# A change to a kernel

A Trainium2 kernel in Tile. Each change is traced through the code before it is run; then its result is given, and at the end why.

## The inputs

From the reference program:

~~~python
D_MODEL = 2048
BATCH = 1
SEQ = 512
DEPTH = 1
PLE_DIM = 256
A_HEADS = 16
A_KV_GROUPS = 4
A_REP = A_HEADS // A_KV_GROUPS
HEAD_DIM = 64
A_WIDTH = A_HEADS * HEAD_DIM
A_KV_WIDTH = A_KV_GROUPS * HEAD_DIM
CMP_LEN = 32
CMP_STRIDE = 16
CMP_RATIO = CMP_LEN // CMP_STRIDE
SEL_BLOCK = 64
SEL_TOP_N = 16
WINDOW = 512
Q_BLOCK = 128
FORCE_BONUS = 1000.0
B_WIDTH = D_MODEL // 2
B_GROUPS = 8
B_GROUP_DIM = B_WIDTH // B_GROUPS
B_CHUNK = 128
N_BRANCHES = 2
NEG = -1e30
EPS = 1e-6
IN_SPLITS = [A_WIDTH,
             6 * A_KV_WIDTH,
             3 * A_HEADS,
             A_WIDTH,
             2 * B_WIDTH,
             B_WIDTH,
             N_BRANCHES * D_MODEL]
IN_WIDTH = int(sum(IN_SPLITS))
SPLIT_IDX = [int(c) for c in np.cumsum(IN_SPLITS)[:-1]]
kernel_name = "hybrid_nsa_gmlp_gated_block"
_drawn_inputs = setup_inputs
def setup_inputs(seed: int = 0) -> dict:
    key = jax.random.key(seed)
    ks = jax.random.split(key, 24)
    f32 = jnp.float32
    nrm = lambda k, shape, sc: jax.random.normal(k, shape, f32) * sc
    L = DEPTH
    return {
        "x": nrm(ks[0], (BATCH, SEQ, D_MODEL), 1.0),
        "p": nrm(ks[1], (DEPTH, BATCH, SEQ, PLE_DIM), 1.0),
        "norm_g": 1.0 + nrm(ks[2], (L, D_MODEL), 0.05),
        "w_in": nrm(ks[3], (L, D_MODEL, IN_WIDTH), D_MODEL ** -0.5),
        "cmp_pe_k": nrm(ks[4], (L, CMP_LEN, HEAD_DIM), 0.1),
        "cmp_w1_k": nrm(ks[5], (L, CMP_LEN, HEAD_DIM, HEAD_DIM), (CMP_LEN * HEAD_DIM) ** -0.5),
        "cmp_w2_k": nrm(ks[6], (L, HEAD_DIM, HEAD_DIM), HEAD_DIM ** -0.5),
        "cmp_pe_v": nrm(ks[7], (L, CMP_LEN, HEAD_DIM), 0.1),
        "cmp_w1_v": nrm(ks[8], (L, CMP_LEN, HEAD_DIM, HEAD_DIM), (CMP_LEN * HEAD_DIM) ** -0.5),
        "cmp_w2_v": nrm(ks[9], (L, HEAD_DIM, HEAD_DIM), HEAD_DIM ** -0.5),
        "ln_v_g": 1.0 + nrm(ks[10], (L, B_WIDTH), 0.05),
        "ln_v_b": nrm(ks[11], (L, B_WIDTH), 0.02),
        "sgu_w": nrm(ks[12], (L, B_GROUPS, B_CHUNK, B_CHUNK), B_CHUNK ** -0.5),
        "sgu_b": 1.0 + nrm(ks[13], (L, B_GROUPS, B_CHUNK), 0.05),
        "w_up_a": nrm(ks[14], (L, A_WIDTH, D_MODEL), A_WIDTH ** -0.5),
        "w_up_b": nrm(ks[15], (L, B_WIDTH, D_MODEL), B_WIDTH ** -0.5),
        "w_out": nrm(ks[16], (L, D_MODEL, D_MODEL), D_MODEL ** -0.5),
        "w_ple": nrm(ks[17], (L, PLE_DIM, D_MODEL), PLE_DIM ** -0.5),
        "w_ple_gate": nrm(ks[18], (L, D_MODEL, D_MODEL), D_MODEL ** -0.5),
        "final_g": 1.0 + nrm(ks[19], (D_MODEL,), 0.05),
    }
def setup_inputs(seed=0):
    import zlib
    import numpy as np
    out = dict(_drawn_inputs(seed))
    spreads = {}
    factors = {'norm_g': 2.693,
     'cmp_pe_k': 8.0,
     'cmp_w1_k': 4.451,
     'cmp_w2_k': 4.421,
     'cmp_pe_v': 21.044,
     'ln_v_g': 8.0,
     'ln_v_b': 33.621,
     'sgu_b': 6.026}
    for name, (base, spread) in spreads.items():
        noise = np.random.default_rng([zlib.crc32(name.encode()), seed]).standard_normal(out[name].shape)
        drawn = base * np.exp(spread * noise) if base else spread * noise
        out[name] = __import__('jax').numpy.asarray(drawn.astype(out[name].dtype))
    for name, factor in factors.items():
        out[name] = (out[name] * factor).astype(out[name].dtype)
    return out
~~~

## The kernel

This version passes the check below.

~~~python
import math
from collections import deque
from contextlib import ExitStack
import numpy as np
import concourse.bass as bass
import concourse.tile as tile
from concourse import mybir
from concourse._compat import with_exitstack
from concourse.masks import make_identity
F32 = mybir.dt.float32
F32R = mybir.dt.float32r
BF16 = mybir.dt.bfloat16
AF = mybir.ActivationFunctionType
ALU = mybir.AluOpType
AX = mybir.AxisListType
PSUM = bass.MemoryType.PSUM
P = 128
S = 512
D = 2048
TT = S // P
KT = D // P
HEADS = 16
GROUPS = 4
HD = 64
NCMP = 32
EPS = 1e-6
MASKED = -3.0e32
C_Q, C_KV, C_G, C_ZA, C_UV, C_ZB, C_M = 0, 1024, 2560, 2608, 3632, 5680, 6704
SLOPE = [float(v) for v in np.power(
    np.float32(2.0), -8.0 * np.arange(1, HEADS + 1, dtype=np.float32) / HEADS).astype(np.float32)]
class Job:
    def __init__(self, name, kind, w, c0, cols, kt, act, evac, banks=None, tail=0):
        self.name, self.kind, self.w, self.c0, self.cols, self.kt = name, kind, w, c0, cols, kt
        self.act, self.evac, self.banks, self.tail = act, evac, banks, tail
        self.per_sub = max(1, 512 // cols)
        self.per_load = 2 * self.per_sub
@with_exitstack
def kernel_body(ctx: ExitStack, tc: tile.TileContext, x, p, norm_g, w_in,
                      pe_k, w1_k, w2_k, pe_v, w1_v, w2_v, ln_g, ln_b, sgu_w, sgu_b,
                      w_up_a, w_up_b, w_out, w_ple, w_ple_gate, final_g, out):
    nc = tc.nc
    x, out = x[0], out[0]
    p = p[0, 0]
    norm_g, w_in, ln_g, ln_b, sgu_w, sgu_b = norm_g[0], w_in[0], ln_g[0], ln_b[0], sgu_w[0], sgu_b[0]
    pe_k, w1_k, w2_k, pe_v, w1_v, w2_v = pe_k[0], w1_k[0], w2_k[0], pe_v[0], w1_v[0], w2_v[0]
    w_up_a, w_up_b, w_out, w_ple, w_ple_gate = w_up_a[0], w_up_b[0], w_out[0], w_ple[0], w_ple_gate[0]
    ctx.enter_context(tc.manual_schedule())
    const = ctx.enter_context(tc.tile_pool(name="const", bufs=1))
    stream = ctx.enter_context(tc.tile_pool(name="stream", bufs=3))
    acts = ctx.enter_context(tc.tile_pool(name="acts", bufs=1))
    psum = ctx.enter_context(tc.tile_pool(name="psum", bufs=2, space=PSUM))
    def bank(kind, name):
        return psum.tile([P, 512], F32, tag=kind, name=name)
    ident = const.tile([P, P], F32, name="ident")
    make_identity(nc, ident)
    eps_t = const.tile([P, 1], F32, name="eps_t")
    nc.gpsimd.memset(eps_t, EPS)
    warm = const.tile([P, 1], F32, name="warm")
    nc.scalar.activation(warm, eps_t, AF.Sqrt)
    ph_act = ExitStack()
    actp = ph_act.enter_context(tc.tile_pool(name="actp", bufs=1, side="right"))
    act_h = actp.tile([P, KT, S], F32R, name="act_h")
    act_l = actp.tile([P, KT, S], F32R, name="act_l")
    ob_h = acts.tile([P, 8, S], F32R, name="ob_h")
    ob_l = acts.tile([P, 8, S], F32R, name="ob_l")
    deferred = []
    def flush():
        todo = list(deferred)
        deferred.clear()
        for f in todo:
            f()
    def high(hi, src, scale=None):
        if scale is None:
            nc.scalar.copy(hi, src)
        else:
            nc.scalar.mul(hi, src, scale)
    def low(hi, lo, src, scale=None):
        if scale is None:
            nc.vector.tensor_tensor(out=lo, in0=src, in1=hi.bitcast(F32), op=ALU.subtract)
        else:
            nc.vector.scalar_tensor_tensor(out=lo, in0=src, scalar=scale, in1=hi.bitcast(F32),
                                           op0=ALU.mult, op1=ALU.subtract)
    def split(hi, lo, src, scale=None, later=False):
        high(hi, src, scale)
        if later:
            deferred.append(lambda: low(hi, lo, src, scale))
        else:
            low(hi, lo, src, scale)
    jobs, subs, loads = [], [], []
    background = deque()
    def add_job(job):
        first = 0
        while first < job.kt:
            n = min(job.per_load, job.kt - first)
            loads.append((job, first, n))
            for k in range(first, first + n, job.per_sub):
                subs.append((job, k, min(job.per_sub, first + n - k), len(loads) - 1))
            first += n
        jobs.append(job)
    raw, parts = {}, {}
    state = {"loads": 0, "high": 0, "low": 0}
    def load_to(i):
        while state["loads"] <= min(i, len(loads) - 1):
            job, k0, n = loads[state["loads"]]
            t = stream.tile([P, n, job.cols], F32, tag="raw", name="raw")
            nc.sync.dma_start(t, job.w[k0 * P:(k0 + n) * P, job.c0:job.c0 + job.cols]
                              .rearrange("(k p) c -> p k c", p=P))
            raw[state["loads"]] = (t, k0)
            state["loads"] += 1
    def split_to(i):
        while state["high"] <= min(i + 1, len(subs) - 1):
            job, k, n, li = subs[state["high"]]
            load_to(li + 1)
            t, k0 = raw[li]
            if k >= job.kt - job.tail:
                hi = f_tiles["th"][:, k - job.kt + job.tail:][:, :n]
            else:
                hi = stream.tile([P, n, job.cols], F32R, tag="hi", name="hi", bufs=4)
            src = t[:, k - k0:k - k0 + n]
            high(hi, src)
            parts[state["high"]] = [hi, None, src]
            state["high"] += 1
        while state["low"] <= min(i, len(subs) - 1):
            job, k, n, li = subs[state["low"]]
            pt = parts[state["low"]]
            if k >= job.kt - job.tail:
                pt[1] = f_tiles["tl"][:, k - job.kt + job.tail:][:, :n]
            else:
                pt[1] = stream.tile([P, n, job.cols], F32R, tag="lo", name="lo")
            low(*pt)
            state["low"] += 1
    done = set()
    def gemm():
        si = 0
        for job in jobs:
            if job.kind == "T":
                ps = bank("g", "ps_" + job.name)
            else:
                ps = [bank(b, f"ps_{job.name}{t}") for t, b in enumerate(job.banks)]
            k = 0
            while k < job.kt - job.tail:
                flush()
                split_to(si + 2 + (k if job.tail else 0))
                for _ in range(2):
                    if background:
                        background.popleft()()
                n = subs[si][2]
                hi, lo, _ = parts.pop(si)
                for j in range(n):
                    ah, al = job.act(k)
                    st, sp = k == 0, k == job.kt - 1
                    if job.kind == "T":
                        nc.tensor.matmul(ps, hi[:, j], ah, start=st, stop=False)
                        nc.tensor.matmul(ps, hi[:, j], al, start=False, stop=False)
                        nc.tensor.matmul(ps, lo[:, j], ah, start=False, stop=sp)
                        yield
                    else:
                        for t in range(TT):
                            o, sl = ps[t][:, :job.cols], slice(t * P, t * P + P)
                            nc.tensor.matmul(o, ah[:, sl], hi[:, j], start=st, stop=False)
                            nc.tensor.matmul(o, ah[:, sl], lo[:, j], start=False, stop=False)
                            nc.tensor.matmul(o, al[:, sl], hi[:, j], start=False, stop=sp)
                            if t < TT - 1:
                                yield
                        if not sp:
                            yield
                    k += 1
                si += 1
            if job.tail:
                split_to(si + job.tail - 1)
                wt = [parts.pop(si + i) for i in range(job.tail)]
                si += job.tail
                for t in range(TT):
                    sl = slice(t * P, t * P + P)
                    for i, (hi, lo, _) in enumerate(wt):
                        ah, al = job.act(k + i)
                        nc.tensor.matmul(ps[t], ah[:, sl], hi[:, 0], start=False, stop=False)
                        nc.tensor.matmul(ps[t], ah[:, sl], lo[:, 0], start=False, stop=False)
                        nc.tensor.matmul(ps[t], al[:, sl], hi[:, 0], start=False, stop=i == job.tail - 1)
                        yield
                    job.evac(ps, t)
            else:
                job.evac(ps)
            done.add(job.name)
            yield
    run = None
    def fill(n):
        for _ in range(n):
            if next(run, None) is None and False:
                return
    def finish(name):
        while name not in done:
            next(run)
        flush()
    ph_ab = ExitStack()
    mid = ph_ab.enter_context(tc.tile_pool(name="mid", bufs=1))
    ph_o = ExitStack()
    o32 = None
    def h_act(k):
        return act_h[:, k], act_l[:, k]
    vt = mid.tile([P, 2, TT, GROUPS, 2 * HD], F32R, name="vt")
    gates = mid.tile([P, TT, 48], F32, name="gates")
    kc_h = mid.tile([P, GROUPS, NCMP], F32R, name="kc_h")
    kc_l = mid.tile([P, GROUPS, NCMP], F32R, name="kc_l")
    vc = mid.tile([P, GROUPS, HD], F32, name="vc")
    def kk(b, g):
        return g * 2 + b
    def evac_k(b, a):
        def f(ps):
            g0, g1 = kk(b, 2 * a), kk(b, 2 * a + 1)
            lo_r, up_r = slice(0, 64), slice(64, 128)
            for dst, srow, g in ((lo_r, lo_r, g0), (up_r, up_r, g1), (up_r, lo_r, g0), (lo_r, up_r, g1)):
                nc.scalar.copy(ob_h[dst, g], ps[srow])
            for dst, srow, g in ((lo_r, lo_r, g0), (up_r, up_r, g1), (up_r, lo_r, g0), (lo_r, up_r, g1)):
                nc.vector.tensor_tensor(out=ob_l[dst, g], in0=ps[srow], in1=ob_h[srow, g].bitcast(F32),
                                        op=ALU.subtract)
        return f
    def evac_v(b):
        def f(ps):
            for t in range(TT):
                src = ps[t][:, :256].rearrange("p (g d) -> p g d", g=GROUPS)
                split(vt[:, b, t, :, 0:HD], vt[:, b, t, :, HD:], src)
                if b == 1:
                    nc.scalar.activation(gates[:, t], ps[t][:, 256:304], AF.Tanh, scale=0.5)
                    nc.vector.tensor_scalar(out=gates[:, t], in0=gates[:, t], scalar1=1.0, scalar2=0.5,
                                            op0=ALU.add, op1=ALU.mult)
        return f
    qs = {}
    def evac_q(ft):
        def f(ps):
            for hh in range(2):
                h = 2 * ft + hh
                sc = 0.125 / SLOPE[h]
                q = mid.tile([P, S], F32R, tag="qs", name=f"qs{h}", bufs=6)
                a = slice(64 * hh, 64 * hh + 64)
                b = slice(64 - 64 * hh, 128 - 64 * hh)
                split(q[a], q[b], ps[a], sc, later=True)
                qs[h] = q
        return f
    half_done = set()
    tmp_pool = {}
    def put_o(ft, sl, t):
        if (ft, sl.start) in half_done:
            nc.gpsimd.tensor_tensor(out=o32[:, ft, sl], in0=o32[:, ft, sl], in1=t, op=ALU.mult)
        else:
            nc.gpsimd.tensor_copy(o32[:, ft, sl], t)
            half_done.add((ft, sl.start))
    def evac_za(ft):
        def f(ps):
            t = tmp_pool["p"].tile([P, S], F32, tag="zt", name="zt", bufs=tmp_pool["n"])
            nc.scalar.activation(t, ps, AF.Tanh, scale=0.5)
            def gate():
                nc.vector.scalar_tensor_tensor(out=t, in0=t, scalar=1.0, in1=ps, op0=ALU.add, op1=ALU.mult)
                for sl in (slice(256, 512), slice(0, 256)):
                    put_o(ft, sl, t[:, sl])
            deferred.append(gate)
        return f
    xs, ys = ("g", "g", "s", "s"), ("t", "t", "o", "o")
    vs_b, vw_b = ("t", "t", "s", "s"), ("o", "o", "t", "t")
    tok = {}
    def evac_c(which, a):
        def f(ps):
            t = tok[which]
            g0, g1 = 2 * a, 2 * a + 1
            nc.scalar.copy(t[0:64, g0, 1:513], ps[0:64])
            nc.vector.tensor_copy(t[64:128, g1, 0:512], ps[64:128])
            nc.scalar.copy(t[64:128, g0, 0:512], ps[0:64])
            nc.vector.tensor_copy(t[0:64, g1, 1:513], ps[64:128])
        return f
    for a in range(2):
        add_job(Job(f"kc{a}", "T", w_in, C_KV + 128 * a, 128, KT, h_act, evac_c("k", a)))
    for a in range(2):
        add_job(Job(f"vc{a}", "T", w_in, C_KV + 256 + 128 * a, 128, KT, h_act, evac_c("v", a)))
    for b, c in ((0, 512), (1, 1024)):
        for a in range(2):
            add_job(Job(f"k{b}{a}", "T", w_in, C_KV + c + 128 * a, 128, KT, h_act, evac_k(b, a)))
    add_job(Job("vs", "N", w_in, C_KV + 768, 256, KT, h_act, evac_v(0), vs_b))
    add_job(Job("vw", "N", w_in, C_KV + 1280, 304, KT, h_act, evac_v(1), vw_b))
    def q_job(ft):
        add_job(Job(f"q{ft}", "T", w_in, C_Q + 128 * ft, 128, KT, h_act, evac_q(ft)))
    def z_job(ft):
        add_job(Job(f"za{ft}", "T", w_in, C_ZA + 128 * ft, 128, KT, h_act, evac_za(ft)))
    for s in "q0 q1 z0 q2 q3 z1 z2 q4 q5 z3 q6 q7 z4 z5 z6 z7".split():
        (q_job if s[0] == "q" else z_job)(int(s[1]))
    phase_b_units = 16 * 14
    c_tiles = {}
    def evac_vn(c):
        def f(ps):
            vn, st = c_tiles["vn"], c_tiles["st"]
            for t in range(TT):
                nc.scalar.activation(vn[:, t, 512 * c:512 * c + 512], ps[t], AF.Gelu_apprx_tanh)
                nc.vector.bn_stats(st[:, t, c], vn[:, t, 512 * c:512 * c + 512])
        return f
    def evac_u(ft):
        def f(ps):
            nc.scalar.activation(c_tiles["uz"][:, ft], ps, AF.Gelu_apprx_tanh)
        return f
    def evac_zb(ft):
        def f(ps):
            uz = c_tiles["uz"]
            t = tmp_pool["p"].tile([P, S], F32, tag="zt", name="zt", bufs=tmp_pool["n"])
            nc.scalar.activation(t, ps, AF.Tanh, scale=0.5)
            nc.vector.scalar_tensor_tensor(out=t, in0=t, scalar=1.0, in1=ps, op0=ALU.add, op1=ALU.mult)
            nc.vector.tensor_tensor(out=t, in0=t, in1=uz[:, ft], op=ALU.mult)
            split(ob_h[:, ft], ob_l[:, ft], t, 0.5)
        return f
    for c in range(2):
        add_job(Job(f"vn{c}", "N", w_in, C_UV + 1024 + 512 * c, 512, KT, h_act, evac_vn(c), (vs_b, vw_b)[c]))
    for ft in range(8):
        add_job(Job(f"u{ft}", "T", w_in, C_UV + 128 * ft, 128, KT, h_act, evac_u(ft)))
    for ft in range(8):
        add_job(Job(f"zb{ft}", "T", w_in, C_ZB + 128 * ft, 128, KT, h_act, evac_zb(ft)))
    oa = {}
    def oa_act(k):
        return oa["h"][:, k], oa["l"][:, k]
    def ob_act(k):
        return ob_h[:, k], ob_l[:, k]
    merge_tiles = {}
    def evac_gate(f, n):
        def e(ps):
            t = tmp_pool["p"].tile([P, S], F32, tag=f"sig{n}", name=f"sig{n}")
            nc.scalar.activation(t, ps, AF.Tanh, scale=0.5)
            merge_tiles[n] = t
            if f == KT - 1 and n == 1:
                for i in range(KT - 1):
                    background.append(merged_split(i))
        return e
    split_done = set()
    def merged_split(f):
        def e():
            split(act_h[:, f], act_l[:, f], merge_tiles["m"][:, f], 0.5)
            split_done.add(f)
            if len(split_done) == KT:
                for tt in range(TT):
                    nc.gpsimd.dma_start(x2[:, tt], x[tt * P:tt * P + P])
        return e
    def evac_up(f, n):
        def e(ps):
            t = merge_tiles[n]
            nc.vector.scalar_tensor_tensor(out=t, in0=t, scalar=1.0, in1=ps, op0=ALU.add, op1=ALU.mult)
            if n == 1:
                nc.gpsimd.tensor_tensor(out=merge_tiles["m"][:, f], in0=merge_tiles[0], in1=t, op=ALU.add)
                if f == KT - 1:
                    background.append(merged_split(f))
        return e
    for f in range(KT):
        add_job(Job(f"ma{f}", "T", w_in, C_M + 128 * f, 128, KT, h_act, evac_gate(f, 0)))
        add_job(Job(f"mb{f}", "T", w_in, C_M + D + 128 * f, 128, KT, h_act, evac_gate(f, 1)))
        add_job(Job(f"ua{f}", "T", w_up_a, 128 * f, 128, 8, oa_act, evac_up(f, 0)))
        add_job(Job(f"ub{f}", "T", w_up_b, 128 * f, 128, 8, ob_act, evac_up(f, 1)))
    def merged_act(k):
        while k not in split_done:
            background.popleft()()
        return act_h[:, k], act_l[:, k]
    def evac_out(cg):
        def e(ps):
            while len(split_done) < KT:
                background.popleft()()
            for t in range(TT):
                sl = x2[:, t, 512 * cg:512 * cg + 512]
                nc.vector.tensor_tensor(out=sl, in0=sl, in1=ps[t], op=ALU.add)
        return e
    add_job(Job("pl0", "N", w_ple, 0, 512, 2, lambda k: p_act(k), lambda ps: evac_ple(0)(ps), ys))
    for cg in range(4):
        add_job(Job(f"wo{cg}", "N", w_out, 512 * cg, 512, KT, merged_act, evac_out(cg), (xs, ys)[cg % 2]))
    def x2_act(k):
        return (oa["h"], oa["l"])[0][:, k] if k < 8 else ob_h[:, k - 8], \
            oa["l"][:, k] if k < 8 else ob_l[:, k - 8]
    f_tiles = {}
    def p_act(k):
        return f_tiles["ph"][:, k], f_tiles["pl"][:, k]
    def evac_ple(cg):
        def e(ps):
            t = f_tiles["pool"].tile([P, TT, 512], F32, tag="ple", name="ple")
            for i in range(TT):
                nc.scalar.copy(t[:, i], ps[i])
            f_tiles["ple"] = t
        return e
    def ple_add(cg, t, sg):
        nc.vector.scalar_tensor_tensor(out=sg, in0=sg, scalar=1.0, in1=f_tiles["ple"][:, t],
                                       op0=ALU.add, op1=ALU.mult)
        sl = x2[:, t, 512 * cg:512 * cg + 512]
        nc.vector.scalar_tensor_tensor(out=sl, in0=sg, scalar=0.5, in1=sl, op0=ALU.mult, op1=ALU.add)
        return sl
    def evac_ple_gate(cg):
        def e(ps):
            sg = [f_tiles["pool"].tile([P, 512], F32, tag="sg", name="sg", bufs=4) for _ in range(TT)]
            for t in range(TT):
                nc.scalar.activation(sg[t], ps[t], AF.Tanh, scale=0.5)
            for t in range(TT):
                sl = ple_add(cg, t, sg[t])
                def squares(t=t, sl=sl):
                    nc.scalar.activation(sg[t], sl, AF.Square, accum_out=f_tiles["ss"][:, t, cg:cg + 1])
                    nc.gpsimd.tensor_tensor(out=sl, in0=sl, in1=f_tiles["fg"][:, 512 * cg:512 * cg + 512], op=ALU.mult)
                background.append(squares)
        return e
    def evac_last(ps, t):
        ss, fg = f_tiles["ss"], f_tiles["fg"]
        sg = f_tiles["pool"].tile([P, 512], F32, tag="sg", name="sg", bufs=4)
        nc.scalar.activation(sg, ps[t], AF.Tanh, scale=0.5)
        if t == TT - 1:
            nc.scalar.activation(warm, eps_t, AF.Sqrt)
        sl = ple_add(3, t, sg)
        nc.scalar.activation(sg, sl, AF.Square, accum_out=ss[:, t, 3:4])
        if t == 0:
            return
        first = 0 if t == 1 else t
        r = f_tiles["pool"].tile([P, 2, 2], F32, tag="rs", name="rs")
        w = t + 1 - first
        nc.vector.tensor_reduce(out=r[:, 0, :w], in_=ss[:, first:t + 1], axis=AX.X, op=ALU.add)
        nc.scalar.activation(r[:, 1, :w], r[:, 0, :w], AF.Sqrt, bias=eps_t, scale=1.0 / D)
        nc.vector.reciprocal(r[:, 0, :w], r[:, 1, :w])
        for i in range(first, t + 1):
            rs = r[:, 0, i - first:i - first + 1]
            nc.vector.tensor_scalar(out=x2[:, i, :1536], in0=x2[:, i, :1536], scalar1=rs, scalar2=None, op0=ALU.mult)
            nc.vector.scalar_tensor_tensor(out=x2[:, i, 1536:], in0=x2[:, i, 1536:], scalar=rs, in1=fg[:, 1536:],
                                           op0=ALU.mult, op1=ALU.mult)
            nc.sync.dma_start(out[i * P:i * P + P], x2[:, i])
        if t == TT - 2:
            nc.scalar.activation(warm, eps_t, AF.Tanh)
    for cg in range(4):
        if cg:
            add_job(Job(f"pl{cg}", "N", w_ple, 512 * cg, 512, 2, p_act, evac_ple(cg), ys))
        add_job(Job(f"pg{cg}", "N", w_ple_gate, 512 * cg, 512, KT, x2_act,
                    evac_ple_gate(cg) if cg < 3 else evac_last, xs, tail=0 if cg < 3 else 8))
    run = gemm()
    with tc.tile_pool(name="xin", bufs=4, side="right") as xin:
        xt = [xin.tile([P, D], F32, tag="xt", name=f"xt{t}") for t in range(TT)]
        gb = xin.tile([P, D], F32, name="gb", bufs=1)
        nc.sync.dma_start(xt[0], x[0:P])
        nc.sync.dma_start(gb, bass.AP(tensor=norm_g.tensor, offset=norm_g.offset, ap=[[0, P], [1, D]]))
        for t in range(1, TT):
            nc.sync.dma_start(xt[t], x[t * P:t * P + P])
        load_to(1)
        def normalise(t):
            sq = xin.tile([P, D], BF16, tag="sq", name="sq", bufs=1)
            st = xin.tile([P, 2], F32, tag="st", name="st")
            nc.scalar.activation(sq, xt[t], AF.Square, accum_out=st[:, 0:1])
            nc.scalar.activation(st[:, 1:2], st[:, 0:1], AF.Sqrt, bias=eps_t, scale=1.0 / D)
            nc.vector.reciprocal(st[:, 0:1], st[:, 1:2])
            nc.vector.scalar_tensor_tensor(out=xt[t], in0=xt[t], scalar=st[:, 0:1], in1=gb,
                                           op0=ALU.mult, op1=ALU.mult)
        normalise(0)
        for t in range(TT):
            if t + 1 < TT:
                normalise(t + 1)
            else:
                split_to(1)
            for kg in range(4):
                b = bank("st"[kg % 2], "ps_x")
                for j in range(4):
                    k = 4 * kg + j
                    nc.tensor.transpose(b[:, j * P:j * P + P], xt[t][:, k * P:k * P + P], ident)
                bv = b.rearrange("p (k t) -> p k t", k=4)
                split(act_h[:, 4 * kg:4 * kg + 4, t * P:t * P + P], act_l[:, 4 * kg:4 * kg + 4, t * P:t * P + P], bv)
    orow = ph_o.enter_context(tc.tile_pool(name="orow", bufs=1, side="right"))
    o32 = orow.tile([P, 8, S], F32, name="o32")
    b0 = mid.tile([P, S], F32, name="b0")
    c0 = mid.tile([P, TT, NCMP], F32, name="c0")
    cm = mid.tile([P, NCMP], F32, name="cm")
    nc.gpsimd.iota(b0, pattern=[[1, S]], base=-384, channel_multiplier=-1, allow_small_or_imprecise_dtypes=True)
    nc.gpsimd.affine_select(out=b0, in_=b0, pattern=[[-1, S]], compare_op=ALU.is_ge, fill=MASKED,
                            base=384, channel_multiplier=1)
    nc.gpsimd.iota(c0, pattern=[[-P, TT], [16, NCMP]], base=31, channel_multiplier=-1,
                   allow_small_or_imprecise_dtypes=True)
    nc.gpsimd.affine_select(out=c0, in_=c0, pattern=[[P, TT], [-16, NCMP]], compare_op=ALU.is_ge, fill=MASKED,
                            base=-31, channel_multiplier=1)
    nc.gpsimd.memset(cm, 1.0)
    nc.gpsimd.affine_select(out=cm, in_=cm, pattern=[[-16, NCMP]], compare_op=ALU.is_ge, fill=0.0,
                            base=-31, channel_multiplier=1)
    with tc.tile_pool(name="cmp", bufs=1) as cmp:
        w1t, w2t, pet = {}, {}, {}
        for n, w1, w2, pe in (("k", w1_k, w2_k, pe_k), ("v", w1_v, w2_v, pe_v)):
            w1t[n] = cmp.tile([P, 16, HD], F32, name="w1" + n)
            nc.gpsimd.dma_start(w1t[n], w1.rearrange("l d e -> (l d) e").rearrange("(m p) e -> p m e", p=P))
            w2t[n] = cmp.tile([HD, 2, HD], F32, name="w2" + n)
            pet[n] = cmp.tile([NCMP, 2, HD], F32, name="pe" + n)
            for i in range(2):
                nc.gpsimd.dma_start(w2t[n][:, i], w2)
                nc.gpsimd.dma_start(pet[n][:, i], pe)
            tok[n] = cmp.tile([P, GROUPS, 546], F32, name="tok" + n)
            nc.gpsimd.memset(tok[n][:, :, 512:546], 0.0)
            nc.gpsimd.memset(tok[n][:, :, 0:1], 0.0)
        finish("kc1")
        for n in "kv":
            b = bank("t", "ps_pe")
            nc.tensor.transpose(b[:, :NCMP], pet[n].rearrange("l i d -> l (i d)"), ident[:NCMP, :NCMP])
            nc.vector.tensor_copy(tok[n][0:64, 0, 513:545], b[0:64, :NCMP])
            nc.vector.tensor_copy(tok[n][64:128, 0, 512:544], b[64:128, :NCMP])
        finish("vc1")
        hid = {}
        def hidden(n):
            b = bank("o", "ps_hid")
            o = b[:HD, :132].rearrange("p (g n) -> p g n", g=GROUPS)
            for m in range(16):
                nc.tensor.matmul(o, w1t[n][:, m], tok[n][:, :, 1 + 2 * m:2 + 2 * m + 512:16],
                                 start=m == 0, stop=m == 15)
                if m % 4 == 3:
                    fill(1)
            c = cmp.tile([HD, 1], F32, name="c" + n)
            nc.vector.tensor_copy(c, b[:HD, 32:33])
            y = cmp.tile([HD, GROUPS, NCMP], F32, name="y" + n)
            nc.vector.tensor_scalar(out=y, in0=o[:, :, :NCMP], scalar1=c, scalar2=None, op0=ALU.add)
            t = cmp.tile([HD, GROUPS, NCMP], F32, name="t" + n)
            nc.scalar.activation(t, y, AF.Tanh, scale=0.5)
            nc.vector.scalar_tensor_tensor(out=y, in0=t, scalar=1.0, in1=y, op0=ALU.add, op1=ALU.mult)
            if n == "k":
                h = cmp.tile([HD, GROUPS, NCMP], F32, name="hidk")
                nc.vector.tensor_scalar(out=h, in0=y, scalar1=0.5, scalar2=None, op0=ALU.mult)
            else:
                h = cmp.tile([HD, GROUPS, 4, NCMP], F32, name="hidv")
                for r in range(4):
                    nc.vector.tensor_scalar(out=h[:, :, r], in0=y, scalar1=0.5, scalar2=None, op0=ALU.mult)
            hid[n] = h
        fill(4)
        hidden("k")
        fill(6)
        hidden("v")
        fill(6)
        b = bank("o", "ps_kc")
        nc.tensor.matmul(b[:, :128], w2t["k"].rearrange("e i f -> e (i f)"),
                         hid["k"].rearrange("e g n -> e (g n)"), start=True, stop=True)
        split(kc_h, kc_l, b[:, :128].rearrange("p (g n) -> p g n", g=GROUPS))
        b = bank("o", "ps_vc")
        for g in range(GROUPS):
            nc.tensor.matmul(b[:, g * HD:g * HD + HD], hid["v"][:, g].rearrange("e r n -> e (r n)"),
                             w2t["v"][:, 0], start=True, stop=True)
        nc.vector.tensor_copy(vc, b[:, :256].rearrange("p (g d) -> p g d", g=GROUPS))
        finish("q1")
    ph_b = ph_ab.enter_context(ExitStack())
    att = ph_b.enter_context(tc.tile_pool(name="att", bufs=1))
    tmp_pool.update(p=att, n=1)
    kcp = att.tile([P, 2, 224], F32R, name="kcp")
    vcb = att.tile([P, 2, P], F32, name="vcb")
    nc.vector.memset(kcp.bitcast(F32), 0.0)
    nc.gpsimd.memset(vcb, 0.0)
    slots = []
    for ft in range(8):
        slots += [(ft, 3, (0,)), (ft, 3, (1,)), (ft, 2, (0,)), (ft, 2, (1,)), (ft, 1, (0, 1)), (ft, 0, (0, 1))]
    prob, obank, oc_t, pct_t = {}, {}, {}, {}
    MOVE = {}
    def scores(s):
        ft, i, br = slots[s]
        finish(f"q{ft}")
        g, n = ft // 2, (i + 1) * P
        st = att.tile([P, 2, 2, 2], F32, tag="st", name="st", bufs=6)
        pts = []
        for hh in range(2):
            h = 2 * ft + hh
            b = bank("s", "ps_s")
            q = qs[h][:, i * P:i * P + P]
            o = b[:, :len(br) * n].rearrange("p (b n) -> p b n", b=len(br))
            s0 = kk(br[0], g)
            nc.tensor.matmul(o, q, ob_h[:, s0:s0 + len(br), :n], start=True, stop=False)
            nc.tensor.matmul(o, q, ob_l[:, s0:s0 + len(br), :n], start=False, stop=True)
            pt = att.tile([P, S], F32, tag="prob", name="prob", bufs=6)
            for j in range(len(br)):
                nc.vector.tensor_tensor_reduce(
                    out=pt[:, j * n:j * n + n], in0=o[:, j], in1=b0[:, 512 - n:], scale=-SLOPE[h], scalar=3.0e38,
                    op0=ALU.add, op1=ALU.min, accum_out=st[:, 0, j, hh:hh + 1])
            pts.append(pt)
        def exps():
            for hh in range(2):
                for j in range(len(br)):
                    sl = pts[hh][:, j * n:j * n + n]
                    nc.scalar.activation(sl, sl, AF.Exp, bias=st[:, 0, j, hh:hh + 1], scale=-1.0,
                                         accum_out=st[:, 1, j, hh:hh + 1])
        deferred.append(lambda: deferred.append(exps))
        prob[s] = (pts, st)
    def weigh(s):
        ft, i, br = slots[s]
        n, nb = (i + 1) * P, len(br)
        pts, st = prob[s]
        nc.vector.reciprocal(st[:, 1, :nb], st[:, 1, :nb])
        gv = gates[:, i].rearrange("p (b h) -> p b h", b=3)[:, 1 + br[0]:1 + br[0] + nb, 2 * ft:2 * ft + 2]
        nc.vector.tensor_tensor(out=st[:, 0, :nb], in0=st[:, 1, :nb], in1=gv, op=ALU.mult)
        for hh in range(2):
            for j in range(nb):
                sl = pts[hh][:, j * n:j * n + n]
                nc.vector.tensor_scalar(out=sl, in0=sl, scalar1=st[:, 0, j, hh:hh + 1], scalar2=None, op0=ALU.mult)
    def blocks(s):
        ft, i, br = slots[s]
        if i == 0:
            return [[(0, 0), (1, 0)]]
        res = []
        for j in range(len(br)):
            ks = list(range(i + 1))
            for a in range(0, len(ks), 2):
                res.append([(j, k) for k in ks[a:a + 2]])
        return res
    moved = {}
    def transpose_probs(s, bi):
        ft, i, br = slots[s]
        n = (i + 1) * P
        pts, _ = prob[s]
        bl = blocks(s)[bi]
        b = bank("t", "ps_t")
        for e, (j, k) in enumerate(bl):
            for hh in range(2):
                c = j * n + k * P
                nc.tensor.transpose(b[:, (2 * e + hh) * P:(2 * e + hh + 1) * P], pts[hh][:, c:c + P], ident)
        w = 256 * len(bl)
        hi = att.tile([P, S], F32R, tag="pth", name="pth", bufs=3)
        lo = att.tile([P, S], F32R, tag="ptl", name="ptl", bufs=3)
        split(hi[:, :w], lo[:, :w], b[:, :w], later=True)
        moved[s, bi] = (hi, lo)
    def values(s, bi):
        ft, i, br = slots[s]
        g = ft // 2
        bl = blocks(s)
        hi, lo = moved.pop((s, bi))
        if i % 2 == 1 and br[0] == 0 and bi == 0:
            obank[ft, i // 2] = bank("o", "ps_o")
        o = obank[ft, i // 2][:, (i % 2) * 256:(i % 2) * 256 + 256]
        for e, (j, k) in enumerate(bl[bi]):
            w = vt[:, br[j], k, g]
            first = br[j] == 0 and bi == 0 and e == 0
            last = br[j] == 1 and bi == len(bl) - 1 and e == len(bl[bi]) - 1
            nc.tensor.matmul(o, w, hi[:, e * 256:e * 256 + 256], start=first, stop=False)
            nc.tensor.matmul(o, w, lo[:, e * 256:e * 256 + 256], start=False, stop=last)
        if i % 2 == 0 and br[-1] == 1 and bi == len(bl) - 1:
            fold(ft, i // 2)
    def fold(ft, hf):
        o = obank.pop((ft, hf)).rearrange("p (i h q) -> p i h q", i=2, h=2)
        t = att.tile([P, S], F32, tag="zt", name="fold")[:, :256].rearrange("p (i q) -> p i q", i=2)
        sl = slice(256 * hf, 256 * hf + 256)
        nc.scalar.copy(t[0:64], o[64:128, :, 0])
        nc.scalar.copy(t[64:128], o[0:64, :, 1])
        def add():
            nc.vector.tensor_tensor(out=t[0:64], in0=t[0:64], in1=o[0:64, :, 0], op=ALU.add)
            nc.vector.tensor_tensor(out=t[64:128], in0=t[64:128], in1=o[64:128, :, 1], op=ALU.add)
            tf = t.rearrange("p i q -> p (i q)")
            nc.gpsimd.tensor_tensor(out=tf, in0=tf, in1=oc_t[ft][:, sl], op=ALU.add)
            put_o(ft, sl, tf)
        deferred.append(add)
    def cmp_keys(g):
        for j, t in ((0, kc_h), (1, kc_l)):
            nc.gpsimd.tensor_copy(kcp[:, j, 96:128], t[:, g].bitcast(F32))
    def cmp_scores(g):
        for ft in (2 * g, 2 * g + 1):
            finish(f"q{ft}")
        b = bank("s", "ps_c")
        for r in range(4):
            for j in range(2):
                nc.tensor.matmul(b, kcp[:, j, 96 - 32 * r:224 - 32 * r], qs[4 * g + r],
                                 start=r == 0 and j == 0, stop=r == 3 and j == 1)
        t = att.tile([P, S], F32, tag="ct", name="ct")
        nc.scalar.copy(t, b)
        pct_t["s"] = t
    def cmp_softmax(g):
        b = bank("s", "ps_c")
        for i in range(TT):
            nc.tensor.transpose(b[:, i * P:i * P + P], pct_t["s"][:, i * P:i * P + P], ident)
        c = att.tile([P, TT, 4, NCMP], F32, tag="ct", name="cs")
        st = att.tile([P, 2, TT, 4], F32, tag="cst", name="cst", bufs=2)
        nc.scalar.copy(c, b.rearrange("p (i r n) -> p i r n", i=TT, r=4))
        def exps():
            for r in range(4):
                nc.scalar.activation(c[:, :, r], c[:, :, r], AF.Exp, scale=SLOPE[4 * g + r])
        def shift():
            nc.vector.tensor_tensor(out=c, in0=c, in1=c0.unsqueeze(2).to_broadcast([P, TT, 4, NCMP]), op=ALU.add)
            nc.vector.tensor_reduce(out=st[:, 0], in_=c, axis=AX.X, op=ALU.max)
            nc.vector.tensor_tensor(out=c, in0=c, in1=st[:, 0].unsqueeze(3).to_broadcast([P, TT, 4, NCMP]),
                                    op=ALU.subtract)
            deferred.append(exps)
        deferred.append(shift)
        pct_t["c"] = (c, st)
    def cmp_weigh(g):
        c, st = pct_t["c"]
        nc.vector.tensor_reduce(out=st[:, 0], in_=c, axis=AX.X, op=ALU.add)
        nc.vector.reciprocal(st[:, 0], st[:, 0])
        nc.vector.tensor_tensor(out=st[:, 1], in0=st[:, 0], in1=gates[:, :, 4 * g:4 * g + 4], op=ALU.mult)
        nc.gpsimd.tensor_tensor(out=c, in0=c, in1=st[:, 1].unsqueeze(3).to_broadcast([P, TT, 4, NCMP]), op=ALU.mult)
        nc.gpsimd.tensor_tensor(out=c[:, 0], in0=c[:, 0], in1=cm.unsqueeze(1).to_broadcast([P, 4, NCMP]), op=ALU.mult)
    def cmp_transpose(g):
        c, _ = pct_t["c"]
        b = bank("s", "ps_c")
        for i in range(TT):
            nc.tensor.transpose(b[:, i * P:i * P + P], c[:, i].rearrange("p r n -> p (r n)"), ident)
        t = att.tile([P, S], F32, tag="pct", name="pct")
        nc.scalar.copy(t, b)
        pct_t["p"] = t
        for r in range(4):
            nc.gpsimd.tensor_copy(vcb[32 * r:32 * r + 32, r // 2, (r % 2) * HD:(r % 2) * HD + HD],
                                  vc[32 * r:32 * r + 32, g])
    def cmp_values(ft):
        b = bank("s", "ps_c")
        nc.tensor.matmul(b, vcb[:, ft % 2], pct_t["p"], start=True, stop=True)
        t = att.tile([P, S], F32, tag="oc", name="oc")
        nc.scalar.copy(t, b)
        oc_t[ft] = t
    off_pe = (cmp_keys, cmp_weigh, weigh)
    cmp_keys(0)
    for f in (cmp_scores, cmp_softmax, cmp_weigh, cmp_transpose):
        fill(5)
        flush()
        f(0)
    n = len(slots)
    credit, per_period = 0.0, (phase_b_units - 20) / (n + 0.5)
    for s in range(n + 3):
        events = []
        if s < n:
            ft, j = slots[s][0], s % 6
            events.append((scores, s))
        if 1 <= s <= n:
            events.append((weigh, s - 1))
        tq = [(transpose_probs, s - 2, bi) for bi in range(len(blocks(s - 2)))] if 2 <= s <= n + 1 else []
        vq = [(values, s - 3, bi) for bi in range(len(blocks(s - 3)))] if s >= 3 else []
        events += tq[:1] + vq[:1]
        if s < n:
            if ft % 2 == 1 and ft < 7 and j == 3:
                events.append((cmp_keys, (ft + 1) // 2))
            if ft % 2 == 1 and ft < 7 and j == 5:
                events.append((cmp_scores, (ft + 1) // 2))
            if ft % 2 == 0 and ft > 0 and j in (0, 1, 3):
                events.append(({0: cmp_softmax, 1: cmp_weigh, 3: cmp_transpose}[j], ft // 2))
            if j == (3 if ft % 2 else 4):
                events.append((cmp_values, ft))
        events += tq[1:] + vq[1:]
        share = per_period / sum(e[0] not in off_pe for e in events)
        for e in events:
            if e[0] not in off_pe:
                flush()
            e[0](*e[1:])
            if e[0] not in off_pe:
                credit += share
                fill(int(credit))
                credit -= int(credit)
    finish("za7")
    flush()
    ph_ab.close()
    oap = ctx.enter_context(tc.tile_pool(name="oap", bufs=1))
    oa["h"] = oap.tile([P, 8, S], F32R, name="oa_h")
    oa["l"] = oap.tile([P, 8, S], F32R, name="oa_l")
    for ft in range(8):
        background.append(lambda ft=ft: split(oa["h"][:, ft], oa["l"][:, ft], o32[:, ft], 0.5))
    with tc.tile_pool(name="mlp", bufs=1) as mlp:
        vn = mlp.tile([P, TT, 1024], F32, name="vn")
        st = mlp.tile([P, TT, 2, 6], F32, name="bst")
        ws = mlp.tile([P, 8, P], F32, name="ws")
        bs = mlp.tile([P, 8, P], F32, name="bs")
        tri = mlp.tile([P, P], F32, name="tri")
        c_tiles.update(vn=vn, st=st)
        nc.sync.dma_start(ws, sgu_w.rearrange("g t s -> t g s"))
        nc.sync.dma_start(bs, bass.AP(tensor=sgu_b.tensor, offset=sgu_b.offset, ap=[[0, P], [P, 8], [1, P]]))
        nc.gpsimd.memset(tri, 1.0)
        nc.gpsimd.affine_select(out=tri, in_=tri, pattern=[[1, P]], compare_op=ALU.is_ge, fill=0.0,
                                base=0, channel_multiplier=-1)
        fill(16)
        for hf in range(2):
            b = bank("o", "ps_w")
            for j in range(4):
                nc.tensor.transpose(b[:, j * P:j * P + P], ws[:, 4 * hf + j], ident)
            nc.vector.tensor_tensor(out=ws[:, 4 * hf:4 * hf + 4], in0=b.rearrange("p (g t) -> p g t", g=4),
                                    in1=tri.unsqueeze(1).to_broadcast([P, 4, P]), op=ALU.mult)
        while background:
            fill(4)
        ph_o.close()
        with tc.tile_pool(name="uzp", bufs=1) as uzp:
            uz = uzp.tile([P, 8, S], F32, name="uz")
            c_tiles["uz"] = uz
            tmp_pool.update(p=uzp, n=2)
            mv = uzp.tile([P, TT, 2], F32, name="mv")
            sd = uzp.tile([P, TT], F32, name="sd")
            zt0 = uzp.tile([P, S], F32, tag="zt", name="zt0", bufs=2)
            nc.gpsimd.memset(zt0[:, 0:1], 0.0)
            with tc.tile_pool(name="lnp", bufs=1) as lnp:
                lg = lnp.tile([P, 1024], F32, name="lg")
                lb = lnp.tile([P, 1024], F32, name="lb")
                for t, src in ((lg, ln_g), (lb, ln_b)):
                    nc.sync.dma_start(t, bass.AP(tensor=src.tensor, offset=src.offset, ap=[[0, P], [1, 1024]]))
                finish("vn1")
                for t in range(TT):
                    nc.vector.bn_aggr(mv[:, t], st[:, t])
                nc.scalar.activation(sd, mv[:, :, 1], AF.Sqrt, bias=eps_t)
                nc.vector.reciprocal(sd, sd)
                for t in range(TT):
                    nc.vector.tensor_scalar(out=vn[:, t], in0=vn[:, t], scalar1=mv[:, t, 0:1], scalar2=sd[:, t:t + 1],
                                            op0=ALU.subtract, op1=ALU.mult)
                    nc.gpsimd.tensor_tensor(out=vn[:, t], in0=vn[:, t], in1=lg, op=ALU.mult)
                    nc.gpsimd.tensor_tensor(out=vn[:, t], in0=vn[:, t], in1=lb, op=ALU.add)
            for g in range(8):
                finish(f"u{g}")
                if g < 2:
                    continue
                for gg in ((0, 1, 2) if g == 2 else (g,)):
                    b = bank("st"[gg % 2], "ps_sv")
                    for c in range(TT):
                        nc.tensor.matmul(b[:, c * P:c * P + P], vn[:, c, gg * P:gg * P + P], ws[:, gg],
                                         start=True, stop=True)
                    sv = vn[:, :, gg * P:gg * P + P]
                    nc.vector.tensor_tensor(out=sv, in0=b.rearrange("p (c t) -> p c t", c=TT),
                                            in1=bs[:, gg].unsqueeze(1).to_broadcast([P, TT, P]), op=ALU.add)
                    nc.gpsimd.tensor_tensor(out=uz[:, gg].rearrange("p (c t) -> p c t", c=TT),
                                            in0=uz[:, gg].rearrange("p (c t) -> p c t", c=TT), in1=sv, op=ALU.mult)
                    fill(3)
            finish("zb7")
    mp = ctx.enter_context(tc.tile_pool(name="mp", bufs=1))
    m32 = mp.tile([P, KT, S], F32, name="m32")
    merge_tiles["m"] = m32
    x2 = m32.rearrange("p f t -> p (f t)").rearrange("p (t c) -> p t c", t=TT)
    fp = ctx.enter_context(tc.tile_pool(name="fp", bufs=1))
    f_tiles["ph"] = fp.tile([P, 2, S], F32R, name="ph")
    f_tiles["pl"] = fp.tile([P, 2, S], F32R, name="pl")
    f_tiles["ss"] = fp.tile([P, TT, 4], F32, name="ss")
    with tc.tile_pool(name="sigp", bufs=2) as sigp:
        tmp_pool["p"] = sigp
        p_nat = sigp.tile([P, TT, 256], F32, name="p_nat", bufs=1)
        nc.gpsimd.dma_start(p_nat, p.rearrange("(t p) c -> p t c", p=P))
        finish("ua8")
        for j in range(2):
            b = bank("o", "ps_p")
            for t in range(TT):
                nc.tensor.transpose(b[:, t * P:t * P + P], p_nat[:, t, j * P:j * P + P], ident)
            split(f_tiles["ph"][:, j], f_tiles["pl"][:, j], b)
        finish(f"ub{KT - 1}")
    ple0 = ctx.enter_context(tc.tile_pool(name="ple0", bufs=1))
    f_tiles["pool"] = ple0
    free_banks = {0: "gs", 1: "to", 2: "gs", 3: "to"}
    for cg in range(4):
        finish(f"wo{cg}")
        if cg == 3:
            ph_act.close()
            fq = f_tiles["pool"] = ctx.enter_context(tc.tile_pool(name="fq", bufs=2))
            fg = f_tiles["fg"] = fq.tile([P, D], F32, name="fg", bufs=1)
            nc.gpsimd.dma_start(fg, bass.AP(tensor=final_g.tensor, offset=final_g.offset, ap=[[0, P], [1, D]]))
            f_tiles["th"] = fq.tile([P, 8, 512], F32R, name="th", bufs=1)
            f_tiles["tl"] = fq.tile([P, 8, 512], F32R, name="tl", bufs=1)
        fill(6)
        for j in range(4):
            k = 4 * cg + j
            b = bank(free_banks[cg][j % 2], "ps_x2")
            for t in range(TT):
                nc.tensor.transpose(b[:, t * P:t * P + P], x2[:, t, k * P:k * P + P], ident)
            h, l = x2_act(k)
            split(h, l, b)
            if cg < 3:
                fill(4)
            else:
                fill(8)
    finish("pg3")
_INS = ["x", "p", "norm_g", "w_in", "cmp_pe_k", "cmp_w1_k", "cmp_w2_k", "cmp_pe_v", "cmp_w1_v", "cmp_w2_v",
        "ln_v_g", "ln_v_b", "sgu_w", "sgu_b", "w_up_a", "w_up_b", "w_out", "w_ple", "w_ple_gate", "final_g"]
_OUTS = [((1, 512, 2048), "float32")]
def kernel(**inputs):
    import concourse.bacc as _bacc
    from concourse.bass_utils import run_bass_kernel_spmd as _run
    nc = _bacc.Bacc("TRN2", target_bir_lowering=False, num_devices=1)
    arrays, args = {}, []
    for name in _INS:
        a = np.ascontiguousarray(inputs[name])
        arrays[f"in_{name}_dram"] = a
        args.append(nc.dram_tensor(f"in_{name}_dram", a.shape, mybir.dt.from_np(a.dtype), kind="ExternalInput").ap())
    for i, (shape, dtype) in enumerate(_OUTS):
        dt = mybir.dt.from_np(np.dtype(dtype))
        args.append(nc.dram_tensor(f"out_{i}_dram", shape, dt, kind="ExternalOutput").ap())
    with tile.TileContext(nc) as tc:
        kernel_body(tc, *args)
    r = _run(nc, [arrays], core_ids=[0])
    return r.results[0]["out_0_dram"]
~~~

## The check

Each version is built for the chip and then run in the instruction-level simulator with its race detector on. The run must end, and the outputs must be finite and agree with the reference within bounds. A version can fail by a data race, a semaphore race, a deadlock, NaN or inf, wrong values, a read of memory that it has not written, or a refusal by the build. The simulator fills memory that was never written with NaN and refuses most reads of bytes that still belong to an earlier tile. Tile gives a tile its slot at its first write; tiles of one tag take their slots in the order in which the code first writes them, while other ready work may be reordered; a deadlock over slots is found when the kernel is built.

## Change 1, to the kernel above

~~~diff
--- before.py
+++ after.py
@@ -153,7 +153,8 @@
                         nc.tensor.matmul(ps, hi[:, j], ah, start=st, stop=False)
                         nc.tensor.matmul(ps, hi[:, j], al, start=False, stop=False)
                         nc.tensor.matmul(ps, lo[:, j], ah, start=False, stop=sp)
-                        yield
+                        if not sp:
+                            yield
                     else:
                         for t in range(TT):
                             o, sl = ps[t][:, :job.cols], slice(t * P, t * P + P)
@@ -180,6 +181,7 @@
                         yield
                     job.evac(ps, t)
             else:
+                flush()
                 job.evac(ps)
             done.add(job.name)
             yield
@@ -692,11 +694,11 @@
     off_pe = (cmp_keys, cmp_weigh, weigh)
     cmp_keys(0)
     for f in (cmp_scores, cmp_softmax, cmp_weigh, cmp_transpose):
-        fill(5)
+        fill(4)
         flush()
         f(0)
     n = len(slots)
-    credit, per_period = 0.0, (phase_b_units - 20) / (n + 0.5)
+    credit, per_period = 0.0, (phase_b_units - 16) / (n + 3)
     for s in range(n + 3):
         events = []
         if s < n:
~~~

### Trace

1. Hunks in the diff's order.
   - T branch of `gemm`: the last k no longer yields between its third matmul and the evacuation. It touches PSUM tag "g" (2 banks) and the unit count.
   - Before the non-tail `job.evac(ps)`: an added `flush()`. It touches whatever is in `deferred`, such as "zt" (1 slot), `qs`, `prob`, "pth"/"ptl" and "o".
   - `fill(5)` becomes `fill(4)`: where the four compression steps of group 0 fall.
   - `per_period`: from (224-20)/48.5 = 4.206 to (224-16)/51 = 4.0784.

2. Unit count. A T job with kt=16 yields at k=0..14, then evacuates and yields after `done.add`: 16 units, previously 17. `phase_b_units = 16 * 14` covers z0 q2 q3 z1 z2 q4 q5 z3 q6 q7 z4 z5 z6 z7, which is 14 jobs, so 224 is now exact. `finish("q1")` stops on q1's final yield, so the count starts at z0, k=0.

3. Does `fill(4)` still give `cmp_softmax` its two flushes before `cmp_weigh(0)`? The deferred `shift` itself defers `exps`. T jobs have `per_sub` = 4, so `flush()` runs at k=0,4,8,12. Softmax is called after 8 units. The next `fill(4)` opens with k=8, whose flush emits `shift`; the explicit `flush()` then emits `exps`. `cmp_weigh` follows both. The alignment holds because 16 is a multiple of 4.

4. Do `scores`' exponentials precede `weigh`? They need two flushes.
   - s=0: 16 units are spent, `scores(0)` runs, and `fill(4)` enters q2 at k=0 and flushes once. The flush before `scores(1)` emits `exps`, and `weigh(0)` comes after it.
   - s=1: `fill(4)` opens k=4, and the flush before `scores(2)` is the second.
   - Middle: the transpose event's flush and the next event's flush suffice.
   - s=48 begins with `weigh(47)`, with no flush of its own. Period 47 has both a transpose and a values event after `scores(47)`, each flushed. No read precedes its write.

5. `qs` has 6 slots, three ft pairs. Could a q job evacuate before the last reader of its slot is emitted? q3 ends at unit 48, about s=7.8, and ft 0's scores end at s=5. q4 ends at 96 (s≈19.6), after ft 1's s=11. q5 ends at 112, near s=23, after s=17. q6 ends at 144 (s≈31), after s=23; q7 at 160 (s≈35), after s=29. No slot waits for a reader emitted later.

6. Are q tiles ready when read? `cmp_scores(2)` at s=23 needs q5, unit 112. By then credit has given int(93.80+3·0.680)=95, plus 16 = 111, so `finish` pushes one unit and flushes the low half. At s=35, q7 needs 160 and 161 are spent. All other uses are later.

7. That forced unit is not charged to credit. Total: 16 + 208 + 1 = 225, or 224 if rounding loses one. Can 225 start vn0 before `ph_ab.close()`? Yes, by one unit after the last `values`. It flushes za7's gate while `att` is open, then writes a "t" bank and `stream` tiles. No later phase-B step takes "t" or "s". `evac_vn` needs `c_tiles["vn"]`, but vn0 has 64 units. The following `fill(16)` still pops two at each of k=1..4, all eight `oa` splits, and `while background` guards `ph_o.close()` anyway. Harmless.

8. Does the new flush emit anything too early? `fold` issues its two copies before deferring `add`; `oc_t[ft]` is written by `cmp_values` before any fold of that ft. `gate` follows its tanh. For "zt", a fold followed by a za evacuation now emits `add` before the new tile's first write, and the flush before `values` emits the gate before a fold. One slot therefore never waits on an unissued reader.

9. Without the yield, the evacuation reads `ps` with only the added `flush()` between it and the final `stop=sp` matmul. Tile tracks that dependence; the Trainium skill's PSUM page demands that an access to the same bank and quadrant be guarded. The next T job takes the other "g" bank, and a pending gate or q low half is emitted at its k=0 flush, before the first bank is needed again.

10. Other fills. The compression block spends 24 units of the four k jobs' 64, so no vs/vw bank meets "o". In the MLP, `fill(3)` three times is 9 units into u3, under 16; after u7 it is 3, so zb0 cannot read `uz` before its multiply. The merge still queues `merged_split` only after mb15's last matmul. The tail path is unchanged, and no tile grows.

11. No fault was found. The riskiest new access is the early vn0 start, closed by the gate's flush at its k=0 and by 64 units before `evac_vn`. The forecast is a pass.

Verdict before the run: it passes the check (chance of passing: 91 in 100).

### Result

The version passed the check.

## Why change 1 passed

A near version deadlocked:

~~~text
DeadlockException: Deadlock detected!
Tile ps_t_5023 (needed by I-5024, InstMatmult from kernel.py::603) is waiting for a slot of tag 't' of pool 'psum' (bufs=2); all of that tag's slots are held by ps_vn00_4997, ps_vn01_4998.
If the tiles on a line above must be live at the same time, raise bufs= for their tag or give some of them another tag.
  line 859, in kernel: with tile.TileContext(nc) as tc:
~~~

From that version to this one:

~~~diff
--- before.py
+++ after.py
@@ -283,5 +283,5 @@
     def z_job(ft):
         add_job(Job(f"za{ft}", "T", w_in, C_ZA + 128 * ft, 128, KT, h_act, evac_za(ft)))
-    for s in "q0 q1 z0 q2 q3 z1 q4 q5 z2 z3 q6 q7 z4 z5 z6 z7".split():
+    for s in "q0 q1 z0 q2 q3 z1 z2 q4 q5 z3 q6 q7 z4 z5 z6 z7".split():
         (q_job if s[0] == "q" else z_job)(int(s[1]))
     phase_b_units = 16 * 14
@@ -699,5 +699,5 @@
         f(0)
     n = len(slots)
-    credit, per_period = 0.0, (phase_b_units - 16) / (n + 0.5)
+    credit, per_period = 0.0, (phase_b_units - 16) / (n + 3)
     for s in range(n + 3):
         events = []
~~~

The easiest place to break is the pacing of phase B. The vn0 job takes banks `vs_b`, `("t", "t", "s", "s")`, and holds them until its evacuation. The attention transposes also draw on tag "t", which has two slots. The last transpose, for slot 47, runs at s=49.

The line that protects it is `credit, per_period = 0.0, (phase_b_units - 16) / (n + 3)`: 208/51 = 4.078 units per period, spread over all 51 periods. Before the s=49 transpose 16+199 units are paid, plus one that `finish` forces for q5, making 216 of the 224 that precede vn0. Unit 225 comes only after the last `values`.

The near version divided 208 by `n + 0.5`, giving 4.289. By hand count its credit reaches 208 midway through s=48. The two remaining fills there issue units 225 and 226, the first matmuls into `ps_vn00_4997` and `ps_vn01_4998`. The s=49 transpose, likely I-5024, then wants `ps_t_5023`. vn0 cannot evacuate before that transpose in emission order, so both "t" slots stay held. This matches the message. The near version's job order does not change the total of 224.

On a chip. No chip run of this version is shown, and a pass in the simulator leaves that open.

The trace in hindsight. The forecast was right. Step 7 decided it: the one possible extra unit falls after the last `values`, so "No later phase-B step takes "t" or "s"" holds. Its counts recompute: 224 units, 225 with the forced one, eight `oa` splits popped by `fill(16)`. Step 6's 93.80 and 111 also recompute, as do the job ends of step 5. 

The run agrees that vn0's early unit is harmless, though by step 7 rounding may have kept that unit from being issued before `ph_ab.close()`. Step 7 did not name how much margin remains: 216 of 224 before the last transpose. No step rested on left-out lines.

To carry over. When a change alters how many units an interleaved generator yields or how they are paced, add up the credit to the last period and check that the next job's first write to a shared PSUM tag comes after the last foreground tile of that tag.
